# A change to a kernel

A Trainium2 kernel in raw Bass. Each change is traced through the code before it is run; then its result is given, and at the end why.

## The inputs

From the reference program:

~~~python
D_MODEL = 1024
BATCH = 1
SEQ = 512
DEPTH = 1
HEAD_DIM = 64
NSA_HEADS = 8
NSA_KV = 2
SWA_HEADS = 8
SWA_KV = 1
CMP_STRIDE = 16
CMP_LEN = 2 * CMP_STRIDE
CMP_HIDDEN = 256
SEL_LEN = 64
SEL_TOPN = 16
SEL_LOCAL = 2
NSA_WINDOW = 512
SWA_WINDOW = 128
Q_BLOCK = 128
D_FF = 2816
ROPE_THETA = 10000.0
RMS_EPS = 1e-6
FFN_HALF = 0.5
NEG_INF = -1e30
FORCE = 1e9
NSA_Q_W = NSA_HEADS * HEAD_DIM
NSA_KV_W = NSA_KV * HEAD_DIM
NSA_GATE_W = 3 * NSA_HEADS
SWA_Q_W = SWA_HEADS * HEAD_DIM
SWA_KV_W = SWA_KV * HEAD_DIM
IN_WIDTHS = (NSA_Q_W, NSA_KV_W, NSA_KV_W, NSA_KV_W, NSA_KV_W, NSA_KV_W, NSA_KV_W, NSA_GATE_W,
             SWA_Q_W, SWA_KV_W, SWA_KV_W, D_MODEL, D_MODEL)
MIX_WIDTH = D_MODEL
HG_WIDTH = MIX_WIDTH // 2
HG_HEADS = 4
HG_DK = HG_WIDTH // HG_HEADS
HG_CHUNK = 64
S5_WIDTH = MIX_WIDTH - HG_WIDTH
S5_GROUP = 16
S5_GROUPS = S5_WIDTH // S5_GROUP
S5_STATE = 64
IN_WIDTH = 4 * HG_WIDTH + S5_WIDTH
PEER_HEADS = 8
PEER_NKEYS = 128
PEER_TOPK = 16
PEER_QDIM = 256
def setup_inputs(seed=0):
    out = dict(first_inputs(seed))
    for name, value in second_inputs(seed + 1).items():
        if name != "x":
            out[name + "_2"] = value
    return out
def setup_inputs(seed=0):
    import zlib
    import numpy as np
    out = dict(_drawn_inputs(seed))
    spreads = {}
    factors = {'norm_ffn1': 5.092,
     'norm_mix': 8.0,
     'cmp_pe_k': 8.0,
     'cmp_pe_v': 10.223,
     'swa_sinks': 42.266,
     'norm_ffn2': 5.856,
     'ada_b_2': 5.795,
     'norm_mix_w_2': 8.0,
     'norm_ffn_w_2': 49.72,
     'hg_lower_bounds_2': 8.0,
     'hg_gnorm_w_2': 24.949,
     's5_a_re_2': 64.0,
     's5_a_im_2': 26.144,
     's5_log_dt_2': 31.584,
     's5_b_re_2': 35.992,
     's5_b_im_2': 34.72,
     's5_c_re_2': 37.264,
     's5_c_im_2': 32.512,
     's5_glu_w_2': 6.06,
     's5_glu_b_2': 64.0,
     'final_norm_w_2': 8.407}
    for name, (base, spread) in spreads.items():
        noise = np.random.default_rng([zlib.crc32(name.encode()), seed]).standard_normal(out[name].shape)
        drawn = base * np.exp(spread * noise) if base else spread * noise
        out[name] = jnp.asarray(drawn.astype(out[name].dtype))
    for name, factor in factors.items():
        out[name] = (out[name] * factor).astype(out[name].dtype)
    return out
~~~

## The kernel

This version passes the check below. Parts that the changes do not touch are left out, as marked.

~~~python
from contextlib import ExitStack
import numpy as np
import concourse.bass as bass
from concourse import mybir
F32 = mybir.dt.float32
F32R = mybir.dt.float32r
I32 = mybir.dt.int32
BF16 = mybir.dt.bfloat16
U32 = mybir.dt.uint32
ALU = mybir.AluOpType
ACT = mybir.ActivationFunctionType
AX = mybir.AxisListType
P = 128
T = 512
D = 1024
KD = D // P
FF = 2816
KF = FF // P
HD = 64
QT = T // P
CMP = 31
EPS = 1e-6
FAR = 1e30
SLOTS = 4
PARTS = 2
WIDE = 4
# ... lines 27 to 43 left out
    def __init__(self, ctx, nc, name, base=0):
        self.sem = nc.alloc_semaphore(name)
        self.base = base
        ctx.callback(self.retired.append, self.sem)
    @classmethod
    def clear_retired(cls, nc):
        nc.clear_and_free_semaphores(list(cls.retired))
        cls.retired.clear()
    def at(self, n):
        return self.base + n
    def passed(self, n):
        self.base += n
class Steps:
    def __init__(self, ctx, nc, name):
        self.sem = ctx.enter_context(nc.semaphore(name))
        self.n = 0
    def then(self, eng, ins):
        self.n += 1
        ins.then_inc(self.sem, 1)
        eng.wait_ge(self.sem, self.n)
# ... lines 64 to 75 left out
    def __init__(self, k, ctx, part):
        self.k, self.part = k, part
        self.weights = k.sbuf("ada_weights", [P, 2, D], ctx=ctx)
        self.cond = k.sbuf("cond", [P, D], ctx=ctx)
        self.product = k.sbuf("ada_product", [P, 2], ctx=ctx)
        self.terms = k.sbuf("ada_terms", [P, D], ctx=ctx)
# ... lines 82 to 104 left out
        at = bass.ds(i * 2 + (self.part * ADA_FFN + s), 1)
# ... lines 106 to 117 left out
        self.nc, self.ctx, self.dram = nc, ctx, dram
# ... lines 119 to 122 left out
        self.high = self.sbuf("ring_high", [P, PARTS, KD * P], F32R)
        self.low = self.sbuf("ring_low", [P, PARTS, KD * P], F32R)
        self.total = self.sbuf("squares_total", [P, T])
        self.vecs = self.sbuf("vecs", [P, NVEC])
        self.ident = self.sbuf("ident", [P, P])
        self.ones = self.sbuf("ones", [P, P])
        self.rs = self.sbuf("rs", [P, T])
        self.square = self.rs
        self.mod = self.sbuf("mod", [P, 6 * KD])
        self.ps = ctx.enter_context(nc.psum_tensor("ps", [P, BANKS, T], F32))
        self.dve_steps = Steps(ctx, nc, "dve_steps")
# ... lines 134 to 136 left out
        self.high_ready = [self.new_sem(f"high{p}_ready") for p in range(PARTS)]
        self.low_ready = [self.new_sem(f"low{p}_ready", 2) for p in range(PARTS)]
# ... lines 139 to 148 left out
        self.squares_ready = self.new_sem("squares_ready")
# ... lines 150 to 154 left out
        self.folded_ready = self.new_sem("squares_folded")
        self.sumsq_ready = self.new_sem("sumsq_ready")
        self.mean_ready = self.new_sem("mean_ready")
        self.root_ready = self.new_sem("root_ready")
        self.scaled_ready = self.new_sem("scaled_ready")
        self.rounded_ready = self.new_sem("rounded_ready")
    def sbuf(self, name, shape, dtype=F32, ctx=None):
        self.names[name] = self.names.get(name, 0) + 1
        if self.names[name] > 1:
            name = f"{name}_{self.names[name]}"
        return (ctx or self.ctx).enter_context(self.nc.sbuf_tensor(name, shape, dtype))
# ... lines 166 to 176 left out
    def vec(self, name):
        at, n = VEC[name]
        return self.vecs[:, at:at + n]
class Split:
    def __init__(self, k, ctx, name, tiles):
        self.high = k.sbuf(f"{name}_high", [P, tiles, T], F32R, ctx)
        self.low = k.sbuf(f"{name}_low", [P, tiles, T], F32R, ctx)
class Stream:
    def __init__(self, k, iters, chunks, parts=PARTS):
        self.k, self.iters, self.chunks, self.parts = k, iters, chunks, parts
        assert len(chunks) % SLOTS == 0
        self.then = k.heads.pop(0) if k.heads else []
        self.n = len(chunks)
        self.opened = [0] * BANKS
        for _, groups in chunks:
# ... lines 192 to 198 left out
    def load(self, sp, beside=None):
# ... lines 200 to 242 left out
    def low_chunk(self, pool, i, j):
        k = self.k
        s, p = j % SLOTS, j % self.parts
        pool.wait_ge(k.high_ready[p].sem, i * (self.n // self.parts) + k.high_ready[p].at(j // self.parts + 1))
        pool.tensor_tensor(k.lows[p], k.ring[:, s], k.highs[p].bitcast(F32), ALU.subtract)\
            .then_inc(k.low_ready[p].sem, 1)
    def split_low(self, pool, beside=None):
# ... lines 250 to 260 left out
        for j in range(1, self.n):
            self.low_chunk(pool, self.iters - 1, j)
        if self.then:
# ... lines 264 to 273 stand in the diff
            p = j % self.parts
            pe.wait_ge(k.low_ready[p].sem, i * (self.n // self.parts) + k.low_ready[p].at(j // self.parts + 1))
            for bank, out, parts, opens, closes, before in groups:
                if opens:
                    pe.wait_ge(k.emptied[bank].sem, i * self.opened[bank] + k.emptied[bank].at(seen[bank]))
                    seen[bank] += 1
# ... lines 280 to 285 stand in the diff
                    pe.matmul(out, k.highs[p][:, w], low, start=False, stop=False)
                    last = pe.matmul(out, k.lows[p][:, w], high, start=False, stop=final)
            last.then_inc(k.used[p].sem, 1)
    def wait_products(self, eng, i, j):
        p = j % self.parts
        eng.wait_ge(self.k.used[p].sem, i * (self.n // self.parts) + self.k.used[p].at(j // self.parts + 1))
    def finish(self):
        for s in range(SLOTS):
            self.k.loaded[s].passed(16 * self.n // SLOTS * self.iters)
        for p in range(self.parts):
            for sem in (self.k.high_ready, self.k.low_ready, self.k.used):
                sem[p].passed(self.n // self.parts * self.iters)
# ... lines 298 to 310 left out
def split_tiles(k, source, to, at=0):
    tiles = source.shape[1]
# ... lines 313 to 315 left out
        def _(act):
            for t in range(tiles):
                act.activation(to.high[:, at + t], source[:, t], ACT.Copy).then_inc(rounded.sem, 1)
        @block.vector
        def _(dve):
            for t in range(tiles):
                dve.wait_ge(rounded.sem, rounded.at(t + 1))
                dve.tensor_tensor(to.low[:, at + t], source[:, t], to.high[:, at + t].bitcast(F32), ALU.subtract)
# ... lines 324 to 332 left out
    def __init__(self, k):
        self.k = k
    def sum(self, pe):
        k = self.k
        pe.matmul(k.ps[:, self.BANK], k.ones[:], k.total[:], start=True, stop=True).then_inc(k.sumsq_ready.sem, 1)
# ... lines 338 to 349 left out
    def finish(self):
        for s in (self.k.sumsq_ready, self.k.mean_ready, self.k.root_ready):
            s.passed(1)
def setup(k, gain):
# ... lines 354 to 356 left out
    with ExitStack() as tmp:
        sq = k.sbuf("first_squares", [P, KD, T], ctx=tmp)
        arrived = [Signal(tmp, nc, f"first_tiles{n}") for n in range(KD // 2)]
        vecs_in = Signal(tmp, nc, "vecs_loaded")
        with nc.Block() as block:
# ... lines 362 to 381 left out
            def _(pe):
                for p in range(PARTS):
                    pe.sem_inc(k.used[p].sem, 1)
            @block.vector
            def _(dve):
# ... lines 387 to 393 left out
                for t in range(KD):
                    rest_under(k, dve, t, gain)
                    if t >= 1:
                        dve.wait_ge(k.squares_ready.sem, k.squares_ready.at(t + 1))
                        k.dve_steps.then(dve, dve.tensor_tensor(k.total[:], sq[:, 0] if t == 1 else k.total[:], sq[:, t], ALU.add))
            @block.gpsimd
            def _(pool):
# ... lines 401 to 403 left out
                for p in range(PARTS):
                    pool.sem_inc(k.low_ready[p].sem, 2)
                pool.wait_ge(k.high_ready[0].sem, 1)
                pool.tensor_tensor(k.low[:, 0], k.ring[:, 0], k.high[:, 0].bitcast(F32), ALU.subtract)\
# ... lines 408 to 475 stand in the diff
        @block.sync
        def _(sp):
            if early is not None:
                early.load(sp)
            stream.load(sp)
        @block.gpsimd
        def _(pool):
            stream.split_low(pool)
        @block.scalar
        def _(act):
            def square(i, j):
# ... lines 487 to 491 left out
                if j % per == per - 1:
                    t = j // per
                    act.wait_ge(k.emptied[t].sem, i + k.emptied[t].at(1))
# ... lines 495 to 500 stand in the diff
        def _(pe):
            stream.multiply(pe)
        @block.vector
        def _(dve):
            def add_tiles(i):
                for t in range(4):
                    stream.wait_products(dve, i, t * per + per - 1)
                    by = scale if isinstance(scale, float) else scale[:, bass.ds(i * 4 + t, 1)]
# ... lines 509 to 519 stand in the diff
                add_tiles(i)
    stream.finish()
    k.tile_squared.passed(KD)
# ... lines 523 to 534 stand in the diff
    product = k.sbuf(f"{name}_product", [P, 2, T], ctx=ctx)
    gated_ready, product_ready, high_ready, low_ready, scaled = sig
    root = Root(k)
    if True:
        stream = plain_stream(k, k.dram[f"{name}_gu"], 2 * KF, 4, KD, k.u)
        ada = Ada(k, ctx, part)
        with nc.Block() as block:
            @block.sync
            def _(sp):
                ada.start(sp)
                stream.load(sp, lambda i: ada.load(sp, i))
            @block.gpsimd
            def _(pool):
                stream.split_low(pool)
            @block.tensor
            def _(pe):
                root.sum(pe)
                stream.multiply(pe)
            @block.scalar
            def _(act):
                root.root(act)
                def epilogue(i, j):
                    if j % 2 == 0:
                        t = j // 2
                        act.wait_ge(scaled[t].sem, i * 2 + scaled[t].at(1))
                        act.wait_ge(product_ready[t].sem, i + product_ready[t].at(0))
                        act.activation(gated[:, t], k.ps[:, j], ACT.Silu).then_inc(gated_ready[t].sem, 1)
                def after(i, j):
# ... lines 563 to 570 left out
            def _(dve):
# ... lines 572 to 574 left out
                with dve.Fori(0, stream.iters) as i:
                    for t in range(2):
# ... lines 577 to 591 left out
                        dve.tensor_tensor(one(hid.low, i * 2 + t), product[:, t], one(hid.high, i * 2 + t).bitcast(F32),
                                          ALU.subtract).then_inc(low_ready[t].sem, 1)
# ... lines 594 to 602 left out
def reduce_angle(k, dve, angle, turns, sine, cosine):
# ... lines 604 to 608 left out
    step = lambda ins: k.dve_steps.then(dve, ins)
# ... lines 610 to 615 left out
    step(dve.tensor_scalar(cosine, sine, np.pi / 2, None, ALU.add))
    step(dve.tensor_scalar(turns, cosine, edge, None, ALU.is_gt))
# ... lines 618 to 624 stand in the diff
        def _(sp):
            if beside is not None:
                beside.load(sp)
            stream.load(sp)
        @block.gpsimd
        def _(pool):
            stream.split_low(pool)
        @block.tensor
# ... lines 633 to 639 stand in the diff
                def epilogue(i, j):
                    stream.wait_products(act, i, j)
                    act.activation(one(dst, i * 4 + j), k.ps[:, j], beside.FUNCTIONS[i]).then_inc(k.emptied[j].sem, 1)
                stream.scalar(act, epilogue, unrolled=True)
            @block.vector
            def _(dve):
                beside.coefficients(dve)
        else:
            @block.scalar
# ... lines 649 to 660 stand in the diff
                        if root is not None:
                            ins = dve.tensor_tensor(one(dst, i * 4 + t), k.ps[:, t], k.rs[:], ALU.mult)
# ... lines 663 to 671 stand in the diff
    with ExitStack() as tmp:
        scaled = Signal(tmp, k.nc, "gates_scaled")
        with k.nc.Block() as block:
            @block.sync
            def _(sp):
                stream.load(sp)
            @block.gpsimd
            def _(pool):
                stream.split_low(pool)
            @block.tensor
            def _(pe):
                stream.multiply(pe)
            @block.scalar
            def _(act):
                def epilogue(i, j):
                    act.wait_ge(scaled.sem, i * 4 + (j + 1))
                    act.activation(one(dst, i * 4 + j), k.ps[:, j], ACT.Sigmoid).then_inc(k.emptied[j].sem, 1)
                stream.scalar(act, epilogue)
            @block.vector
            def _(dve):
                for i in range(stream.iters):
                    for t in range(4):
                        stream.wait_products(dve, i, t)
                        dve.tensor_tensor(k.ps[:, t], k.ps[:, t], k.rs[:], ALU.mult).then_inc(scaled.sem, 1)
# ... lines 696 to 712 left out
            def _(sp):
                sp.dma_start(raw[:], k.dram["positions"].to_broadcast((P, T))).then_inc(loads.sem, 16)
                sp.dma_start(c.cmp_pe[:], k.dram["cmp_pe"]).then_inc(c.cmp_loaded.sem, 16)
                sp.dma_start(c.cmp_w2[:], k.dram["cmp_w2"]).then_inc(c.cmp_loaded.sem, 16)
                sp.dma_start(c.cmp_w1[:], k.dram["cmp_w1"]).then_inc(c.cmp_loaded.sem, 16)
            @block.vector
            def _(dve):
                dve.wait_ge(loads.sem, 16)
                k.dve_steps.then(dve, dve.tensor_copy(posf[:], raw[:]))
                k.dve_steps.then(dve, dve.tensor_scalar(posf[:], posf[:], k.vec("freq"), None, ALU.mult))
                reduce_angle(k, dve, posf[:], turns[:], c.sin[:], c.cos[:])
                dve.sem_inc(reduced.sem, 1)
            @block.scalar
            def _(act):
                act.wait_ge(reduced.sem, 1)
                act.activation(c.sin[:], c.sin[:], ACT.Sin)
                act.activation(c.cos[:], c.cos[:], ACT.Sin)
# ... lines 730 to 761 left out
        scaled = Signal(tmp, nc, "tables_scaled")
        with nc.Block() as block:
            @block.tensor
            def _(pe):
                for n, t in enumerate(order):
                    if n >= 2:
                        pe.wait_ge(sined.sem, n - 1)
                    pe.matmul(k.ps[:, n % 2], c.rot[:], proj[:, t], start=True, stop=True).then_inc(turned.sem, 1)
            @block.scalar
            def _(act):
                act.wait_ge(cosined.sem, len(keys))
                act.activation(c.cos[:], c.cos[:], ACT.Copy, scale=-SCALE).then_inc(scaled.sem, 1)
                act.wait_ge(sined.sem, len(keys))
                act.activation(c.sin[:], c.sin[:], ACT.Copy, scale=-SCALE).then_inc(scaled.sem, 1)
# ... lines 776 to 804 left out
        hid = k.sbuf("cmp_hid", [P, 2, 2, 2 * CMP], ctx=tmp)
        part = k.sbuf("cmp_part", [P, 2, CMP], ctx=tmp)
# ... lines 807 to 837 left out
            def _(act):
                for t in range(2):
                    act.wait_ge(first.sem, t + 1)
                    for kv in range(2):
                        act.activation(hid[:, kv, t], k.ps[:, 2 * kv + t, 0:2 * CMP], ACT.Gelu_apprx_tanh)\
                           .then_inc(act_done.sem, 1)
# ... lines 844 to 877 left out
        def _(dve):
            for b in range(n_banks):
                dve.wait_ge(turned.sem, turned.at(b + 1))
                for n in range(4 * b, min(4 * b + 4, len(sources))):
                    ins = dve.tensor_copy(dst[n], k.ps[:, b % BANKS, (n % 4) * P:(n % 4 + 1) * P])
                ins.then_inc(copied.sem, 1)
# ... lines 884 to 893 left out
        shifted = Signal(tmp, nc, "cmp_shifted")
# ... lines 895 to 916 left out
            def _(act):
                act.wait_ge(shifted.sem, 1)
                act.activation(probs[:], probs[:], ACT.Exp, scale=-1.0).then_inc(exped.sem, 1)
                for qt in range(QT):
                    act.wait_ge(turned.sem, 2 * qt + 1)
                    act.activation(keyed[:, qt, 0:4], four(2 * qt), ACT.Copy).then_inc(copied_a.sem, 1)
# ... lines 923 to 951 left out
            def _(act):
                act.activation(sigm[:], vtok[:, 2, :, HD:HD + 24], ACT.Sigmoid)
# ... lines 954 to 960 left out
        sem = lambda name: Signal(tmp, nc, name)
# ... lines 962 to 1127 left out
    stream = Stream(k, KD // 4, chunks)
    with ExitStack() as tmp:
        part = k.sbuf("branch_part", [P, 2, T], ctx=tmp)
# ... lines 1131 to 1135 left out
            def _(sp):
                stream.load(sp)
            @block.gpsimd
            def _(pool):
                stream.split_low(pool)
            @block.tensor
            def _(pe):
                stream.multiply(pe)
            @block.scalar
            def _(act):
                stream.scalar(act)
# ... lines 1147 to 1166 left out
def mixer1(k):
    nc = k.nc
    with ExitStack() as ctx:
# ... lines 1170 to 1200 left out
        residual(k, k.dram["w_out"], KD, merged, 1.0, gain=k.vec("norm_ffn2"))
CHUNK = 16
NCH = T // CHUNK
# ... lines 1204 to 1215 stand in the diff
    lanes = lambda ap: ap.rearrange("p h (c j) -> p (h c) j", j=CHUNK)
    heads = lambda ap: ap.rearrange("p h (c j) -> p h c j", j=CHUNK)
    with ExitStack() as outer:
# ... lines 1219 to 1302 left out
        rest = k.sbuf("hg_rest", [P, HEADS2, T], ctx=tmp)
# ... lines 1304 to 1317 left out
            def _(pool):
                k.pool_steps.then(pool, pool.memset(inside[:], 1.0))
                k.pool_steps.then(pool, pool.affine_select(out=inside[:], in_=inside[:], compare_op=ALU.is_ge, fill=0.0,
                                                           base=0, pattern=[[-CHUNK, own]], channel_multiplier=1))
                pool.affine_select(out=inside[:], in_=inside[:], compare_op=ALU.is_ge, fill=0.0, base=CHUNK - 1,
                                   pattern=[[CHUNK, own]], channel_multiplier=-1).then_inc(marked.sem, 1)
# ... lines 1324 to 1406 left out
        sq = k.sbuf("hg_sq", [P, HEADS2, T], ctx=tmp)
        squared = Signal(tmp, nc, "hg_squared")
        summed = Signal(tmp, nc, "hg_squares_summed")
        mean = Signal(tmp, nc, "hg_mean_ready")
        root = Signal(tmp, nc, "hg_root_ready")
        with nc.Block() as block:
            @block.scalar
            def _(act):
                act.activation(sq[:], out, ACT.Square).then_inc(squared.sem, 1)
                act.wait_ge(mean.sem, 1)
                act.activation(sq[:], sq[:], ACT.Sqrt).then_inc(root.sem, 1)
            @block.tensor
            def _(pe):
                pe.wait_ge(squared.sem, 1)
                for h in range(HEADS2):
                    mm = pe.matmul(k.ps[:, h], k.ones[:], sq[:, h], start=True, stop=True)
                mm.then_inc(summed.sem, 1)
# ... lines 1424 to 1433 left out
SPAN = 4
# ... lines 1435 to 1438 left out
class Poles:
    def __init__(self, k, ctx):
# ... lines 1441 to 1458 left out
    def angles(self, dve):
        k, s = self.k, self.small
        step = lambda ins: k.dve_steps.then(dve, ins)
# ... lines 1462 to 1466 left out
        step(dve.tensor_tensor(s[:, 0], self.raw[:, 0], self.raw[:, 2], ALU.mult))
        step(dve.tensor_tensor(s[:, 1], self.raw[:, 1], self.raw[:, 2], ALU.mult))
# ... lines 1469 to 1475 stand in the diff
    def factors(self, dve):
        k, s = self.k, self.small
        step = lambda ins: k.dve_steps.then(dve, ins)
# ... lines 1479 to 1505 left out
class ChunkedS5:
    FUNCTIONS = (ACT.Silu, ACT.Sigmoid, ACT.Copy, ACT.Silu)
    def __init__(self, k, ctx):
# ... lines 1509 to 1527 left out
        step = lambda ins: k.dve_steps.then(dve, ins)
# ... lines 1529 to 1563 left out
    def turns_of_chunks(self, dve):
        k = self.k
        step = lambda ins: k.dve_steps.then(dve, ins)
# ... lines 1567 to 1571 left out
        def twice():
# ... lines 1573 to 1585 left out
        while n < SPANS:
# ... lines 1587 to 1589 left out
            for first in range(0, S5T, fit):
                g = slice(first, first + fit)
                by = lambda m: now[:, m, g].unsqueeze(1).unsqueeze(3).to_broadcast((P, 2, fit, n))
# ... lines 1593 to 1598 left out
            if n < SPANS:
                twice()
# ... lines 1601 to 1607 stand in the diff
        rotated = Signal(tmp, nc, "s5_chunks_rotated")
        scanned = Signal(tmp, nc, "s5_chunks_scanned")
        state = Signal(tmp, nc, "s5_states_ready")
        lagged = Signal(tmp, nc, "s5_lags_multiplied")
        cleared = Signal(tmp, nc, "s5_lags_cleared")
# ... lines 1613 to 1615 left out
        with nc.Block() as block:
            @block.tensor
            def _(pe):
# ... lines 1619 to 1622 left out
                def feed_unit(r):
                    for a in range(4):
                        for at in range(SPAN):
                            for c in range(2):
                                mm = feed(r, a, at, c)
                    mm.then_inc(fed.sem, 1)
                def lags():
                    for a in range(4):
                        for r in range(UNITS):
                            rows = slice(32 * r, 32 * (r + 1))
                            out = k.ps[rows, 7, a * P:(a + 1) * P].rearrange("p (l h) -> p l h", l=SPAN)
                            for c in range(2):
                                mm = pe.matmul(out, s.inputs[:, c, 4 * r + a], s.read[:, 0:SPAN, c, 4 * r + a],
# ... lines 1636 to 1669 left out
            def _(sp):
                sp.wait_ge(fed.sem, UNITS)
                sp.dma_start(s.glu_w, k.dram["glu_w"]).then_inc(s.glu_loaded.sem, 16)
            @block.gpsimd
            def _(pool):
                pool.memset(s.lag[:], 0.0).then_inc(cleared.sem, 1)
# ... lines 1676 to 1715 left out
def s5_glu(k, y, w, loads, out):
    nc = k.nc
    with ExitStack() as tmp:
# ... lines 1719 to 1721 left out
        with nc.Block() as block:
# ... lines 1723 to 1731 left out
            def _(pe):
                pe.wait_ge(loads.sem, 16)
                pe.wait_ge(acted.sem, 4)
                for m in range(4):
                    for x in range(4):
                        mm = pe.matmul(k.ps[:, m], w[:, x, m * P:(m + 1) * P], y[:, x], start=x == 0, stop=x == 3)
                    mm.then_inc(product.sem, 1)
            @block.vector
            def _(dve):
# ... lines 1741 to 1753 stand in the diff
            s5_chunks(k, chunked, state_in)
            state = k.sbuf("s5_mixed", [P, 4, T], ctx=inner)
            s5_glu(k, state_in, chunked.glu_w, chunked.glu_loaded, state)
            split_tiles(k, state, k.u, 4)
# ... lines 1758 to 1763 stand in the diff
LOW = -3.0e38
def top16(k, dve, tables):
    step = lambda ins: k.dve_steps.then(dve, ins)
    for src, work, values, index in tables:
        ins = dve.max(values[:, 0:8], src)
# ... lines 1769 to 1771 left out
        ins = dve.match_replace(work, values[:, 0:8], src, LOW)
    step(ins)
    for src, work, values, index in tables:
        ins = dve.max(values[:, 8:16], work)
    step(ins)
    for src, work, values, index in tables:
        ins = dve.max_index(index[:, 8:16], values[:, 8:16], work)
# ... lines 1779 to 1781 left out
DT = T - GT
WT = 16
HT = 8
NB = DT // WT
# ... lines 1786 to 1790 left out
FETCHED = 6 if GB else 4
# ... lines 1792 to 1796 left out
class Experts:
    def __init__(self, k, ctx):
        sem = lambda name, base=0: Signal(ctx, k.nc, name, base)
# ... lines 1800 to 1813 left out
        self.sum = k.ps[:, 6:8].rearrange("p b n -> p (b n)")
# ... lines 1815 to 1827 left out
    def add_row(self, dve, c):
        rows, by = self.rows[:, c % FETCHED, D:2 * D], self.coef[:, c:c + 1]
        dve.wait_ge(self.gated.sem, c + 1)
        if c == 0:
            dve.tensor_scalar(self.sum, rows, by, None, ALU.mult).then_inc(self.added.sem, 1)
        else:
            dve.wait_ge(self.added.sem, c)
            dve.scalar_tensor_tensor(self.sum, rows, by, self.sum, ALU.mult, ALU.add).then_inc(self.added.sem, 1)
# ... lines 1836 to 1843 left out
class Choices:
    def __init__(self, k, ctx):
        self.names = k.sbuf("choice_names", [P, 2, DT, 2], BF16, ctx)
        self.gates = k.sbuf("choice_gates", [P, PIECES, DT, 2], BF16, ctx)
        self.count = k.sbuf("expert_count", [P, P], BF16, ctx)
def u_chunk(k, iters, per, at, banks, before=None):
# ... lines 1850 to 1854 left out
    return Stream(k, iters, [chunk(e) for e in range(per)], WIDE)
def route(k, x, choices, acts):
    nc = k.nc
# ... lines 1858 to 1864 stand in the diff
        which = k.sbuf("peer_which", [P, PH, 2, TOPK], U32, ctx)
        whichf = k.sbuf("peer_whichf", [P, 2, PH, 2, TOPK], ctx=ctx)
        cand = k.sbuf("peer_cand", [P, PH, TOPK, TOPK], ctx=ctx)
        top = k.sbuf("peer_top", [P, PH, TOPK], ctx=ctx)
        place = k.sbuf("peer_place", [P, PH, TOPK], U32, ctx)
        part = k.sbuf("peer_part", [P, 2, PH, TOPK], U32, ctx)
# ... lines 1871 to 1877 left out
        total = k.sbuf("peer_total", [P, QT, PH], ctx=ctx)
# ... lines 1879 to 1890 left out
        shifted = Signal(ctx, nc, "peer_shifted")
# ... lines 1892 to 1894 left out
        def score(pe, qt):
            for quad in range(4):
                if qt >= 1:
                    pe.wait_ge(ranked.sem, (qt - 1) * 4 + quad + 1)
                for m in range(4):
                    t = 4 * quad + m
                    mm = pe.matmul(k.ps[:, quad, m * P:(m + 1) * P], q[:, t, qt * P:(qt + 1) * P],
# ... lines 1902 to 1906 left out
        stream = u_chunk(k, QT, TURN, 0, (4, 5, 6, 7), lambda e: next_block if e == 12 else None)
        with nc.Block() as block:
            @block.sync
            def _(sp):
                sp.dma_start(keys[:], k.dram["peer_keys"]).then_inc(loads.sem, 16)
                stream.load(sp)
# ... lines 1913 to 2020 left out
def keep_acts(k, x, act, stream, acts, first, banks, after=None):
# ... lines 2022 to 2034 left out
    stream.scalar(act, epilogue, store, unrolled=True)
# ... lines 2036 to 2038 left out
        rest = room[:, 0:3].rearrange("p h a b -> p (h a b)").rearrange("p (s t) -> p s t", t=DT)
# ... lines 2040 to 2060 left out
            def _(act):
                act.wait_ge(turned.sem, 1)
                for b in range(4):
                    act.activation(k.h[:, b], k.ps[:, b], ACT.Copy)
# ... lines 2065 to 2123 left out
        stream = u_chunk(k, U_ITERS, 8, EARLY, (4, 5), weights_of)
        with nc.Block() as block:
            @block.sync
            def _(sp):
                stream.load(sp)
            @block.tensor
            def _(pe):
                stream.multiply(pe)
            @block.gpsimd
            def _(pool):
                for c in range(fetched + FETCHED - 2):
                    x.fetch(k, pool, c)
# ... lines 2136 to 2162 left out
                def low(n):
                    if n <= 8 * U_ITERS:
                        stream.low_chunk(dve, n // 8, n % 8)
# ... lines 2166 to 2195 left out
        weights = k.sbuf("group_weights", [P, 2, NB, 8 * WT], ctx=tmp)
        product = k.sbuf("expert_product", [P, 3, DT], ctx=tmp)
        high = k.sbuf("expert_coef_high", [P, WIDE, DT], F32R, tmp)
        low = k.sbuf("expert_coef_low", [P, WIDE, DT], F32R, tmp)
# ... lines 2200 to 2204 left out
        high_ready = Signal(tmp, nc, "coef_high_ready")
        low_ready = Signal(tmp, nc, "coef_low_ready")
        fetched = PER_U * U_ITERS
        source = lambda j: lambda i: peer_v_rows(k.dram)[bass.ds(i * 8 + j, 1), :, :].rearrange("a p n -> p (a n)")
        stream = Stream(k, V_ITERS, [(source(j), []) for j in range(8)], WIDE)
# ... lines 2210 to 2223 left out
            def _(sp):
                stream.load(sp)
                sp.dma_start(final[:], k.dram["final_rows"]).then_inc(final_loaded.sem, 16)
                sp.wait_ge(final_loaded.sem, 16)
# ... lines 2228 to 2306 left out
def finish_tokens(k, x, final):
    nc = k.nc
    with ExitStack() as tmp:
        gated = k.sbuf("gated_rows", [P, 2, D], ctx=tmp)
        squares = k.sbuf("row_squares", [P, QT], ctx=tmp)
        root = k.sbuf("row_root", [P, QT], ctx=tmp)
        squared = Signal(tmp, nc, "rows_squared")
        rooted = Signal(tmp, nc, "rows_rooted")
        ready = Signal(tmp, nc, "rows_ready")
# ... lines 2316 to 2318 left out
        with nc.Block() as block:
            @block.vector
            def _(dve):
# ... lines 2322 to 2332 left out
                dve.tensor_scalar(root[:], squares[:], 1.0 / D, EPS, ALU.mult, ALU.add).then_inc(squared.sem, 1)
                dve.wait_ge(rooted.sem, 1)
                step(dve.reciprocal(root[:], root[:]))
                for b in range(QT):
                    dve.scalar_tensor_tensor(rows[:, b], rows[:, b], root[:, b:b + 1], final[:], ALU.mult, ALU.mult)\
                       .then_inc(ready.sem, 1)
            @block.scalar
            def _(act):
                act.wait_ge(squared.sem, 1)
                act.activation(root[:], root[:], ACT.Sqrt).then_inc(rooted.sem, 1)
            @block.sync
            def _(sp):
                for b in range(QT):
# ... lines 2346 to 2358 stand in the diff
            weigh(k, x, choices, acts)
        combine(k, x)
def signals_of_loops(k):
    pair = lambda name, base=0: [k.new_sem(f"{name}{b}", base) for b in range(2)]
    k.ffn_signals = (pair("gated_ready"), pair("product_ready", 1), pair("hid_high_ready"), pair("hid_low_ready", 1),
                     pair("unit_scaled"))
    with k.nc.Block() as block:
        @block.vector
        def _(dve):
            for b in range(2):
                dve.sem_inc(k.ffn_signals[1][b].sem, 1)
                dve.sem_inc(k.ffn_signals[3][b].sem, 1)
def build(nc, dram):
    with ExitStack() as ctx:
        acts = nc.dram_tensor("expert_acts", (P, P, DT), F32, kind="Internal").ap()
        weights = nc.dram_tensor("expert_weights", (NB, P, P, WT), F32, kind="Internal").ap()
# ... lines 2375 to 2381 stand in the diff
            signals_of_loops(k)
            ffn(k, "ffn1", 0, k.ffn_signals, then=k.vec("norm_mix"))
            mixer1(k)
# ... lines 2385 to 2395 stand in the diff
def down_chunks(w):
    c = np.zeros((KD, P, 3 * KD, P), w.dtype)
    c[:, :, :KF] = w.reshape(KF, P, KD, P).transpose(2, 1, 0, 3)
# ... lines 2399 to 2401 left out
def projection_columns():
    nq, kc, vc, ksl, vsl, kwn, vwn, ng, sq, sk, sv, ga, gb = np.cumsum(
# ... lines 2404 to 2406 left out
    tiles = [np.r_[head(nq, j), head(nq, 4 + j)] for j in range(4)]
# ... lines 2408 to 2414 left out
def lay_out(a):
# ... lines 2416 to 2424 left out
    tiles = tiles8(w)
# ... lines 2426 to 2438 left out
    tiles = tiles8(first("w_in_2"))
    out["w_in_2"], out["w_in_2_state"] = tiles[:16], tiles[16:]
    out["w_out_2"] = tiles8(first("w_out_2"))
    out["peer_wq"] = tiles8(first("peer_wq_2"))
# ... lines 2443 to 2452 left out
    for n, part in enumerate(("re", "im")):
# ... lines 2454 to 2476 left out
def kernel(**inputs):
# ... lines 2478 to 2481 left out
    dram = {n: nc.dram_tensor(f"in_{n}", a.shape, mybir.dt.from_np(a.dtype), kind="ExternalInput").ap()
            for n, a in arrays.items()}
    dram["y"] = nc.dram_tensor("out_y", (QT, P, D), F32, kind="ExternalOutput").ap()
# ... lines 2485 to 2488 left out
~~~

## The check

Each version is built for the chip and then run in the instruction-level simulator with its race detector on. The run must end, and the outputs must be finite and agree with the reference within bounds. A version can fail by a data race, a semaphore race, a deadlock, NaN or inf, wrong values, a read of memory that it has not written, or a refusal by the build. The simulator fills memory that was never written with NaN and refuses most reads of bytes that still belong to an earlier tile. The race detector takes semaphore waits and drains, with what follows from them, as order. Queue order serves between TensorE's matmuls and transposes, except in the row-tile case below; on another engine it does not order a compute instruction's write after an earlier compute instruction's read, whatever the distance. It also counts as data races, when nothing orders them, two engines on one PSUM bank and 32-partition quadrant, reads included; two matmuls from different row tiles of one tiling mode into one bank and quadrant; and two Pool instructions in which different Q7 cores both read or both write the same 16 partitions, the cores being counted from each operand's start partition. A wait on an engine's compute instruction covers its earlier compute instructions. Most reads of SBUF or PSUM bytes last written under another tensor's name are refused, padding included.

## Change 1, to the kernel above

~~~diff
--- before.py
+++ after.py
@@ -264,10 +264,14 @@
             self.low_chunk(pool, self.iters, 0)
         if beside is not None:
             beside(self.iters - 1)
-    def multiply(self, pe):
-        with pe.Fori(0, self.iters) as i:
+    def multiply(self, pe, ready=None):
+        if ready is not None:
+            self.multiply_once(pe, 0, ready)
+            if self.iters == 1:
+                return
+        with pe.Fori(0 if ready is None else 1, self.iters) as i:
             self.multiply_once(pe, i)
-    def multiply_once(self, pe, i):
+    def multiply_once(self, pe, i, ready=None):
         k = self.k
         seen = [0] * BANKS
         for j, (_, groups) in enumerate(self.chunks):
@@ -280,6 +284,8 @@
                 for m, (tile, high, low) in enumerate(parts):
                     if before is not None:
                         before(pe, i, m)
+                    if ready is not None and j == 0:
+                        ready(pe, m)
                     w = slice(tile * P, (tile + 1) * P)
                     first, final = opens and m == 0, closes and m == len(parts) - 1
                     pe.matmul(out, k.highs[p][:, w], high, start=first, stop=False)
@@ -408,68 +414,72 @@
                     .then_inc(k.low_ready[0].sem, 1)
     k.squares_ready.passed(KD)
     k.tiles_rounded.passed(KD)
-def norm(k, gain, out, shift=None, plain=None, summed=False):
-    nc = k.nc
-    with ExitStack() as tmp:
-        sq = k.sbuf("norm_squares", [P, KD, T], ctx=tmp)
-        total = k.total
-        scaled = sq if plain is None else plain
-        def rest(eng, t):
-            eng.wait_ge(k.rounded_ready.sem, k.rounded_ready.at(t + 1))
-            eng.tensor_tensor(out.low[:, t], sq[:, t], out.high[:, t].bitcast(F32), ALU.subtract)
-        with nc.Block() as block:
-            @block.scalar
-            def _(act):
-                if not summed:
-                    for t in range(KD):
-                        act.activation(sq[:, t], k.h[:, t], ACT.Square).then_inc(k.squares_ready.sem, 1)
-                act.wait_ge(k.mean_ready.sem, k.mean_ready.at(1))
-                act.activation(k.rs[:], k.rs[:], ACT.Sqrt).then_inc(k.root_ready.sem, 1)
-                if plain is None:
-                    for t in range(KD):
-                        act.wait_ge(k.scaled_ready.sem, k.scaled_ready.at(t + 1))
-                        act.activation(out.high[:, t], sq[:, t], ACT.Copy).then_inc(k.rounded_ready.sem, 1)
-            @block.tensor
-            def _(pe):
-                if not summed:
-                    pe.wait_ge(k.folded_ready.sem, k.folded_ready.at(1))
-                pe.matmul(k.ps[:, 0], k.ones[:], total[:], start=True, stop=True).then_inc(k.sumsq_ready.sem, 1)
-            if plain is None:
-                @block.gpsimd
-                def _(pool):
-                    for t in range(1, KD, 2):
-                        rest(pool, t)
-            @block.vector
-            def _(dve):
-                if not summed:
-                    for t in range(1, KD):
-                        dve.wait_ge(k.squares_ready.sem, k.squares_ready.at(t + 1))
-                        ins = dve.tensor_tensor(total[:], sq[:, 0] if t == 1 else total[:], sq[:, t], ALU.add)
-                        if t < KD - 1:
-                            k.dve_steps.then(dve, ins)
-                    ins.then_inc(k.folded_ready.sem, 1)
-                dve.wait_ge(k.sumsq_ready.sem, k.sumsq_ready.at(1))
-                dve.tensor_scalar(k.rs[:], k.ps[:, 0], 1.0 / D, EPS, ALU.mult, ALU.add).then_inc(k.mean_ready.sem, 1)
-                dve.wait_ge(k.root_ready.sem, k.root_ready.at(1))
-                k.dve_steps.then(dve, dve.reciprocal(k.rs[:], k.rs[:]))
-                for t in range(KD):
-                    ins = dve.scalar_tensor_tensor(scaled[:, t], k.h[:, t], gain[:, t:t + 1], k.rs[:],
-                                                   ALU.mult, ALU.mult)
-                    if shift is not None:
-                        k.dve_steps.then(dve, ins)
-                        ins = dve.tensor_scalar(scaled[:, t], scaled[:, t], shift[:, t:t + 1], None, ALU.add)
-                    ins.then_inc(k.scaled_ready.sem, 1)
-                    if plain is None and t % 2 == 1:
-                        rest(dve, t - 1)
-    if not summed:
-        k.squares_ready.passed(KD)
-        k.folded_ready.passed(1)
-    k.scaled_ready.passed(KD)
-    if plain is None:
-        k.rounded_ready.passed(KD)
-    for s in (k.sumsq_ready, k.mean_ready, k.root_ready):
-        s.passed(1)
-def residual(k, weights, kin, moving, scale, early=None, gain=None):
+class ShiftedNorm:
+    def __init__(self, k, ctx, gain, shift, twice=None):
+        self.k, self.gain, self.shift, self.twice = k, gain, shift, twice
+        self.scaled = k.sbuf("norm_scaled", [P, 3, T], ctx=ctx)
+        self.by = k.sbuf("norm_by", [P, T], ctx=ctx) if twice else k.rs
+        sem = lambda name: Signal(ctx, k.nc, f"{name}_{2 if twice else 1}")
+        self.scaled_ready, self.high_ready, self.low_ready = sem("norm_scaled_ready"), sem("norm_high_ready"), sem("norm_low_ready")
+    def sum(self, pe):
+        k = self.k
+        mm = pe.matmul(k.ps[:, 7], k.ones[:], k.total[:], start=True, stop=True)
+        if self.twice:
+            mm = pe.matmul(k.ps[:, 6], k.ones[:], k.total_after, start=True, stop=True)
+        mm.then_inc(k.sumsq_ready.sem, 1)
+    def ready(self, pe, t):
+        pe.wait_ge(self.low_ready.sem, t + 1)
+    def round(self, act):
+        k = self.k
+        act.wait_ge(k.mean_ready.sem, k.mean_ready.at(1))
+        ins = act.activation(self.by[:], self.by[:], ACT.Sqrt)
+        if self.twice:
+            ins.then_inc(k.root_ready.sem, 1)
+            ins = act.activation(k.rs[:], k.rs[:], ACT.Sqrt)
+        ins.then_inc(k.root_ready.sem, 1)
+        for t in range(KD):
+            act.wait_ge(self.scaled_ready.sem, t + 1)
+            act.activation(k.u.high[:, t], self.scaled[:, t % 3], ACT.Identity, bias=self.shift[:, t:t + 1])\
+               .then_inc(self.high_ready.sem, 1)
+    def scale(self, dve):
+        k = self.k
+        step = lambda ins: k.dve_steps.then(dve, ins)
+        dve.wait_ge(k.sumsq_ready.sem, k.sumsq_ready.at(1))
+        ins = dve.tensor_scalar(k.rs[:], k.ps[:, 7], 1.0 / D, EPS, ALU.mult, ALU.add)
+        if self.twice:
+            step(ins)
+            step(dve.tensor_scalar(self.by[:], k.ps[:, 6], 1.0 / D, None, ALU.mult))
+            ins = dve.scalar_tensor_tensor(self.by[:], k.rs[:], EPS, self.by[:], ALU.mult, ALU.add)
+        ins.then_inc(k.mean_ready.sem, 1)
+        dve.wait_ge(k.root_ready.sem, k.root_ready.at(1))
+        step(dve.reciprocal(self.by[:], self.by[:]))
+        def low(t):
+            dve.wait_ge(self.high_ready.sem, t + 1)
+            dve.scalar_tensor_tensor(k.u.low[:, t], self.scaled[:, t % 3], self.shift[:, t:t + 1],
+                                     k.u.high[:, t].bitcast(F32), ALU.add, ALU.subtract).then_inc(self.low_ready.sem, 1)
+        for t in range(KD):
+            if t >= 3:
+                dve.wait_ge(self.low_ready.sem, t - 2)
+            dve.scalar_tensor_tensor(self.scaled[:, t % 3], k.h[:, t], self.gain[:, t:t + 1], self.by[:], ALU.mult, ALU.mult)\
+               .then_inc(self.scaled_ready.sem, 1)
+            if t >= 1:
+                low(t - 1)
+        low(KD - 1)
+    def after(self, dve):
+        if not self.twice:
+            return
+        k = self.k
+        dve.wait_ge(k.root_ready.sem, k.root_ready.at(2))
+        k.dve_steps.then(dve, dve.reciprocal(k.rs[:], k.rs[:]))
+        for t in range(KD):
+            ins = dve.scalar_tensor_tensor(k.h[:, t], k.h[:, t], self.twice[:, t:t + 1], k.rs[:], ALU.mult, ALU.mult)
+        k.dve_steps.then(dve, ins)
+    def finish(self):
+        k = self.k
+        k.sumsq_ready.passed(1)
+        k.mean_ready.passed(1)
+        k.root_ready.passed(2 if self.twice else 1)
+def residual(k, weights, kin, moving, scale, early=None, gain=None, after=None):
     stream = plain_stream(k, weights, KD, 4, kin, moving)
     per = -(-kin // KD)
     with k.nc.Block() as block:
@@ -495,6 +505,9 @@
                     if gain is not None:
                         split_under(k, act, i * 4 + t, gain)
                     act.wait_ge(k.tile_folded.sem, i * 4 + k.tile_folded.at(t))
+                    if after is not None:
+                        n = i * 4 + t
+                        act.activation(k.square_after, k.h[:, n], ACT.Square, scale=after[:, n:n + 1])
                     act.activation(k.square[:], one(k.h, i * 4 + t), ACT.Square).then_inc(k.tile_squared.sem, 1)
             stream.scalar(act, after=square, unrolled=True)
         @block.tensor
@@ -509,11 +522,15 @@
                     dve.scalar_tensor_tensor(one(k.h, i * 4 + t), k.ps[:, t], by, one(k.h, i * 4 + t),
                                              ALU.mult, ALU.add).then_inc(k.emptied[t].sem, 1)
                     dve.wait_ge(k.tile_squared.sem, i * 4 + k.tile_squared.at(t + 1))
+                    if after is not None:
+                        dve.tensor_tensor(k.total_after, k.total_after, k.square_after, ALU.add)
                     dve.tensor_tensor(k.total[:], k.total[:], k.square[:], ALU.add).then_inc(k.tile_folded.sem, 1)
                     if gain is not None:
                         rest_under(k, dve, i * 4 + t, gain)
                     dve.wait_ge(k.tile_folded.sem, i * 4 + k.tile_folded.at(t + 1))
             k.dve_steps.then(dve, dve.memset(k.total[:], 0.0))
+            if after is not None:
+                k.dve_steps.then(dve, dve.memset(k.total_after, 0.0))
             for i in range(stream.iters):
                 if early is not None:
                     early.work(dve, i)
@@ -523,12 +540,12 @@
     k.tile_folded.passed(KD)
     if gain is not None:
         k.tiles_rounded.passed(KD)
-def ffn(k, name, part, sig, early=None, then=None):
+def ffn(k, name, part, sig, early=None, then=None, after=None):
     with ExitStack() as ctx:
         hid = Split(k, ctx, f"{name}_hid", KF)
         with ExitStack() as wide:
             gated_units(k, name, part, sig, hid, wide)
-        residual(k, k.dram[f"{name}_down"], KF, hid, 0.5, early(k, ctx) if early is not None else None, then)
+        residual(k, k.dram[f"{name}_down"], KF, hid, 0.5, early(k, ctx) if early is not None else None, then, after)
 def gated_units(k, name, part, sig, hid, ctx):
     nc = k.nc
     gated = k.sbuf(f"{name}_gated", [P, 2, T], ctx=ctx)
@@ -618,7 +635,7 @@
     step(dve.scalar_tensor_tensor(cosine, turns, -TWO_PI, cosine, ALU.mult, ALU.add))
     step(dve.tensor_scalar(cosine, cosine, edge, -edge, ALU.min, ALU.max))
     step(dve.tensor_scalar(sine, sine, edge, -edge, ALU.min, ALU.max))
-def copy_tiles(k, weights, tiles, dst, moving, beside=None, root=None):
+def copy_tiles(k, weights, tiles, dst, moving, beside=None, root=None, shifted=None):
     stream = plain_stream(k, weights, tiles, 4, KD, moving)
     with k.nc.Block() as block:
         @block.sync
@@ -633,7 +650,9 @@
         def _(pe):
             if root is not None:
                 root.sum(pe)
-            stream.multiply(pe)
+            if shifted is not None:
+                shifted.sum(pe)
+            stream.multiply(pe, shifted.ready if shifted is not None else None)
         if beside is not None:
             @block.scalar
             def _(act):
@@ -649,12 +668,16 @@
             def _(act):
                 if root is not None:
                     root.root(act)
+                if shifted is not None:
+                    shifted.round(act)
                 stream.scalar(act)
             @block.vector
             def _(dve):
                 if root is not None:
                     root.mean(dve)
                     root.inverse(dve)
+                if shifted is not None:
+                    shifted.scale(dve)
                 with dve.Fori(0, stream.iters) as i:
                     for t in range(4):
                         stream.wait_products(dve, i, t)
@@ -663,9 +686,13 @@
                         else:
                             ins = dve.tensor_copy(one(dst, i * 4 + t), k.ps[:, t])
                         ins.then_inc(k.emptied[t].sem, 1)
+                if shifted is not None:
+                    shifted.after(dve)
     stream.finish()
     if root is not None:
         root.finish()
+    if shifted is not None:
+        shifted.finish()
 def gate_tiles(k, weights, tiles, dst, moving, source, split):
     stream = plain_stream(k, weights, tiles, 4, KD, moving)
     rounded = k.tiles_rounded
@@ -1204,12 +1231,6 @@
 HEADS2 = 4
 LANES = HEADS2 * NCH
 S5T = 16
-def modulation(k, gain):
-    with k.nc.Block() as block:
-        @block.vector
-        def _(dve):
-            for n, (name, scale) in enumerate((("norm_mix_w_2", 1), ("norm_ffn_w_2", 4))):
-                dve.scalar_tensor_tensor(gain[:, n], k.mod[:, scale * KD:(scale + 1) * KD], 1.0, k.vec(name), ALU.add, ALU.mult)
 def hgrn(k, proj, out):
     nc = k.nc
     Q, F, V, G = 0, 4, 8, 12
@@ -1469,7 +1490,12 @@
         reduce_angle(k, dve, s[:, 1], s[:, 4], s[:, 3], s[:, 2])
         dve.sem_inc(self.turned.sem, 1)
     def work(self, dve, i):
+        k = self.k
         if i == 0:
+            step = lambda ins: k.dve_steps.then(dve, ins)
+            for n, (name, scale) in enumerate((("norm_mix_w_2", 1), ("norm_ffn_w_2", 4))):
+                step(dve.scalar_tensor_tensor(k.gain[:, n], k.mod[:, scale * KD:(scale + 1) * KD], 1.0, k.vec(name), ALU.add, ALU.mult))
+            step(dve.tensor_tensor(k.gain[:, 2], k.gain[:, 0], k.vec("norm_final"), ALU.mult))
             self.angles(dve)
         else:
             self.factors(dve)
@@ -1601,7 +1627,7 @@
 def s5_chunks(k, s, u):
     nc = k.nc
     with ExitStack() as tmp:
-        part = k.sbuf("s5_part", [P, 2, T], ctx=tmp)
+        part = k.after
         w = (k.total, k.rs)
         x = k.sbuf("s5_x", [P, 2, 2, T], ctx=tmp)
         fed = Signal(tmp, nc, "s5_chunks_fed")
@@ -1741,13 +1767,13 @@
                 for m in range(4):
                     dve.wait_ge(gated.sem, m + 1)
                     dve.tensor_tensor(out[:, m], out[:, m], y[:, m], ALU.mult)
-def mixer2(k, gain):
-    modulation(k, gain)
-    norm(k, gain[:, 0], k.u, k.mod[:, 0:KD])
+def mixer2(k):
     with ExitStack() as ctx:
         state_in = k.sbuf("s5_in", [P, 4, T], ctx=ctx)
         proj = k.sbuf("proj2", [P, 16, T], ctx=ctx)
-        copy_tiles(k, k.dram["w_in_2_state"], 4, state_in, k.u)
+        with ExitStack() as inner:
+            shifted = ShiftedNorm(k, inner, k.gain[:, 2], k.mod[:, 0:KD], k.vec("norm_final"))
+            copy_tiles(k, k.dram["w_in_2_state"], 4, state_in, k.u, shifted=shifted)
         with ExitStack() as inner:
             chunked = ChunkedS5(k, inner)
             copy_tiles(k, k.dram["w_in_2"], 16, proj, k.u, beside=chunked)
@@ -1758,6 +1784,7 @@
         mixed = k.sbuf("hg_mixed", [P, 4, T], ctx=ctx)
         hgrn(k, proj, mixed[:])
         split_tiles(k, mixed, k.u)
+    Signal.clear_retired(k.nc)
     residual(k, k.dram["w_out_2"], KD, k.u, k.mod[:, 2 * KD:3 * KD])
 PH = 8
 TOPK = 16
@@ -1858,7 +1885,9 @@
     with ExitStack() as ctx:
         q = x.rows[:, 0:4].rearrange("p s (t n) -> p (s t) n", n=T)
         keys = k.sbuf("peer_keys", [P, 2, P], ctx=ctx)
-        copy_tiles(k, k.dram["peer_wq"], 2 * PH, q, k.u)
+        with ExitStack() as inner:
+            shifted = ShiftedNorm(k, inner, k.gain[:, 1], k.mod[:, 3 * KD:4 * KD])
+            copy_tiles(k, k.dram["peer_wq"], 2 * PH, q, k.u, shifted=shifted)
         work = k.sbuf("peer_work", [P, 4, P], ctx=ctx)
         cand_work = k.sbuf("peer_cand_work", [P, PH, TOPK * TOPK], ctx=ctx)
         best = k.sbuf("peer_best", [P, PH, 2, TOPK], ctx=ctx)
@@ -2346,13 +2375,12 @@
                     sp.wait_ge(ready.sem, b + 1)
                     sp.dma_start(k.dram["y"][b], rows[:, b]).then_inc(stored.sem, 16)
                 sp.wait_ge(stored.sem, 16 * QT)
-def peer(k, gain):
+def peer(k):
     with ExitStack() as ctx:
         x = Experts(k, ctx)
         k.widen(ctx)
         with ExitStack() as mid:
             k.u = Split(k, mid, "u", KD)
-            norm(k, gain[:, 1], k.u, k.mod[:, 3 * KD:4 * KD], summed=True)
             choices = Choices(k, mid)
             acts = k.sbuf("kept_acts", [P, ACTS, DT], ctx=mid)
             route(k, x, choices, acts)
@@ -2375,7 +2403,7 @@
         dram = dict(dram, expert_acts=acts, expert_weights=weights)
         Signal.retired.clear()
         k = Kernel(nc, ctx, dram)
-        gain = k.sbuf("gain", [P, 2, KD])
+        k.gain = k.sbuf("gain", [P, 3, KD])
         with ExitStack() as dense:
             k.u = Split(k, dense, "u", KD)
             setup(k, k.vec("norm_ffn1"))
@@ -2385,11 +2413,11 @@
             k.poles = k.sbuf("s5_poles", [P, 4, POLES], ctx=dense)
             k.turns = k.sbuf("s5_unit_turns", [P, 3, S5T], ctx=dense)
             k.bounds = k.sbuf("hg_bounds", [P, 3, HEADS2], ctx=dense)
-            ffn(k, "ffn2", 1, k.ffn_signals, early=Poles)
-            norm(k, k.vec("norm_final"), None, plain=k.h, summed=True)
-            mixer2(k, gain)
-        Signal.clear_retired(nc)
-        peer(k, gain)
+            k.after = k.sbuf("squares_after", [P, 2, T], ctx=dense)
+            k.total_after, k.square_after = k.after[:, 0], k.after[:, 1]
+            ffn(k, "ffn2", 1, k.ffn_signals, early=Poles, after=k.vec("norm_final"))
+            mixer2(k)
+        peer(k)
 def tiles8(w):
     kin, n = w.shape
     return w.reshape(kin // P, P, n // P, P).transpose(2, 1, 0, 3).reshape(n // P, P, kin)
~~~

### Trace

1. The diff, in order.
 - `multiply`/`multiply_once`: optional `ready`, first trip peeled, `Fori` from 1.
 - `norm` goes. `ShiftedNorm` adds `norm_scaled` [P,3,T], `norm_by` [P,T] and three signals, and uses banks 7 and 6, `k.rs`, `k.h` and `k.u`.
 - `residual`: with `after`, also `square_after` and `total_after`. `ffn` passes it on.
 - `copy_tiles`: `shifted` hooks on PE, ACT and DVE.
 - `modulation` moves into `Poles.work(0)`; `k.gain` has three rows.
 - `s5_chunks`: `part = k.after`.
 - `mixer2`: `clear_retired` now stands before the last residual.
 - `route` uses `ShiftedNorm` and `peer` drops `norm`; `build` allocates `k.after`.

2. Peeled PE loop. The state projection has 4 tiles with chunks 0..3, so `iters` is 1: `multiply_once(pe, 0, ready)` and return. The router query has 16 tiles, `iters` 4: one peeled trip, then i = 1, 2, 3. Waits such as `i * (self.n // self.parts) + k.low_ready[p].at(...)` take the same numbers as before, with i = 0 a plain integer. In chunk 0, m runs 0..7 and `ready(pe, m)` waits for `low_ready` 1..8. Chunk 1 onward needs no wait, since PE has already passed 8. The count is closed.

3. Can the first trip deadlock? PE issues `sum` first, raising `sumsq_ready`. DVE waits for it, writes `rs`, raises `mean_ready`. ACT waits for that, takes the roots, then waits for `scaled_ready` t+1. DVE scales tile 0 before any `low`, then scales tile 1, then `low(0)` waits for `high_ready` 1, which needs only scaled tile 0. At t = 3 DVE waits for `low_ready` 1, raised by `low(0)` issued at t = 1. At t = 7 it waits for 5, from `low(4)` issued at t = 5. ACT reaches `stream.scalar` after eight rounds, none depending on PE products. There is no cycle.

4. Are the three slots of `scaled` safe? Slot 0 is rewritten at t = 3. Its readers are ACT's Identity of tile 0, and `low(0)`. `low(0)` waited for `high_ready` 1, so `low_ready` 1 covers both reads. The same holds for t = 7 on slot 1 with value 5. `low(t-1)` reads `scaled` written by DVE itself: its wait for `high_ready` t follows ACT's wait for `scaled_ready` t, a chain of semaphores. `k.u.high` is read after the same wait. PE reads both halves only behind `low_ready`, which implies the high half.

5. `rs` and `by` in the doubled case. DVE writes `rs` from bank 7, `step` waits; writes `by` from bank 6, `step` waits; then `by = rs*EPS + by` raises `mean_ready`. ACT roots `by`, raising `root_ready` to 1, then `rs`, raising it to 2. DVE inverts `by` at 1 and `rs` at `at(2)`. Both increments come from one engine, and `finish` passes 2. In the router case `by` is `k.rs`, one increment and one passed. Both sums stand behind one increment on the second matmul, which covers the first. Banks 6 and 7 are not the products' banks 0 to 3.

6. Is the algebra right? Let A = mean(h²)+eps. The final-normed row is h·w/√A. Its own mean square plus eps is M2/A + eps, where M2 = mean((h·w)²). Multiplying by A gives M2 + eps·A, exactly `by`. The gain is `gain0 * norm_final`, and the shift is ACT's bias. `low` computes scaled + shift − high. The values agree up to rounding.

7. `after` rewrites `k.h` in place. Earlier DVE reads of `k.h` were scale instructions; queue order on DVE would not order a write after them. The added line `k.dve_steps.then(dve, dve.reciprocal(k.rs[:], k.rs[:]))` waits on a later DVE instruction, which covers them. No other engine reads `k.h` in this block's printed lines. The last multiply is stepped, covering the others.

8. `residual` with `after`. ACT waits for `tile_folded` at(t), then writes `square_after` and `square`; the increment on the second covers the first. DVE waits for `tile_squared` t+1, adds into `total_after`, then `total`, raising `tile_folded`, and waits for it at t+1 before the next tile. So at t = 0, 1 and 7 both accumulators and both square buffers are ordered in both directions. `total_after` is cleared with a stepped memset before use, so NaN from fresh memory does not enter. `after[:, n:n+1]` needs an integer n, and the stream is `unrolled=True`. ACT scale as a [P,1] operand is legal by the Trainium skill's ScalarE activation page.

9. Is `k.gain` written before its first read, and from a finished `k.mod`? `work(dve, 0)` runs in ffn2's residual, after `gated_units` and its `Ada` part 1. The columns needed are 8..15 and 32..39. The deciding `Ada` index constants are left out; the printed order puts both parts before this point. Row 2 reads row 0 after a `step`. The reads come in later blocks.

10. `k.after` reused as `s5_part`: the same shape and size, the tensor name stays `squares_after`, and its sums were consumed by the earlier `copy_tiles`. `k.total` is cleared again by mixer2's residual before the router's sum, which writes bank 7 only.

11. `clear_retired` moved up. `residual` creates no `Signal`; those retired belong to closed contexts. New signals in `peer` are now separated from the clear by the whole residual, a wider gap. Signals of `ShiftedNorm` start at zero and are waited by absolute counts.

12. Space. ffn2 grows by 4 KiB plus 32 bytes for gain; the printed large items (hidden 88, `u` 32, `h` 16, ring 16, splits 16, `ada` and gated about 24, total and rs 4) make about 196 KiB before that and small tables, leaving room under about 208 KiB, though left-out shapes keep the sum approximate. In `mixer2` 8 KiB of `ShiftedNorm` is released before `ChunkedS5`. In `route` its 6 KiB is released before work buffers larger than that.

13. Weighing. The riskiest new access is the in-place rewrite of `k.h` in `after`, closed by the stepped reciprocal. Next is the read of half-built `k.u`, closed by `ready` on chunk 0. What remains is the ffn2 space total and the semaphore supply, neither of which printed lines show exceeded. The forecast is a pass.

Verdict before the run: it passes the check (chance of passing: 83 in 100).

### Result

The version passed the check. It also gave the right result on a Trainium2 chip.

## Why change 1 passed

A near version failed with a semaphore race:

~~~text
SemaphoreRace: DVE (I-9319) increments semaphore 174:norm_scaled_ready_1 from 0 to 1 but is not ordered after Pool (I-8913), which cleared it: on hardware the increment may land before that and be discarded.
~~~

From that version to this one:

~~~diff
--- before.py
+++ after.py
@@ -1785,4 +1785,5 @@
         hgrn(k, proj, mixed[:])
         split_tiles(k, mixed, k.u)
+    Signal.clear_retired(k.nc)
     residual(k, k.dram["w_out_2"], KD, k.u, k.mod[:, 2 * KD:3 * KD])
 PH = 8
@@ -2417,5 +2418,4 @@
             ffn(k, "ffn2", 1, k.ffn_signals, early=Poles, after=k.vec("norm_final"))
             mixer2(k)
-        Signal.clear_retired(nc)
         peer(k)
 def tiles8(w):
~~~

The easiest thing to break was the reuse of retired semaphores. `Signal.clear_retired` calls `nc.clear_and_free_semaphores`, and the message shows the clear running on Pool. In the near version it stood directly before `peer(k)`. There `ShiftedNorm` for the router made `norm_scaled_ready_1`, and DVE raised it from 0 to 1 with nothing ordering that after Pool's clear. The removed `norm` had used only the long-lived `k.` signals at that place.

Here the clear stands before `residual(k, k.dram["w_out_2"], ...)`. That residual supplies the order. After the clear, Pool runs `stream.split_low(pool)`, whose `low_chunk` raises `low_ready`. PE waits for it before its products and raises `used`. DVE's `stream.wait_products` waits for `used` before each tile, so from the second tile on every DVE increment follows the clear (chunk 0's low part was made before it, by the stream before). ACT gets the same order through its wait on `k.emptied[t]`, which DVE raises.

The rule comes from the message: an increment must be ordered after the clear of its semaphore, or on hardware it may be discarded. Here a wait on a later Pool compute instruction, `low_chunk`'s, covers the clear too; the check's printed rule speaks only of an engine's earlier compute instructions.

The trace in hindsight. The forecast was right. Step 11 reached the deciding place, "separated from the clear by the whole residual", but gave distance, not order: it named neither Pool's clear nor the chain `low_ready`, `used`, `wait_products` that orders DVE after it. Step 13 left the hazard out of its risks and named the in-place rewrite of `k.h` first.

Step 9 rested on left-out `Ada` lines, step 12 on left-out shapes, and step 11's "`residual` creates no `Signal`" partly on the unprinted `plain_stream`. The pass settles the doubts of step 13: the ffn2 space and the semaphore supply both suffice.

To carry over. When a change adds short-lived semaphores, or moves the clear that recycles them, trace a chain of waits from the clearing engine to the first increment of each recycled semaphore. Code standing between the two helps only through such a chain or a barrier.
